# Bidirectional RWKV and retention mixing with a gated convolutional feed-forward network

A Trainium2 kernel in Tile, and a series of changes to it. Each change is traced through the code, then its result is given.

The kernel's large projections multiply float32 data on TensorE by splitting each operand into a high and a low `F32R` part and summing three matmuls in PSUM. `start` forms the modulated inputs and the first projections, `context` and `latent_proj_rw` prepare the recurrent inputs in DRAM tiles, and `retention` handles eight retention heads. For each of eight batches `rw_prep` builds chunked operands, `rw_chain` steps a two-direction state through eight chunks of 64, and `rw_out` normalises and gates the result; the next batch is prepared between the chain and the output of the current one. `mix_out` and `ffn` finish the block. Tile pools give every SBUF and PSUM tile a slot under its tag, and Tile places all the semaphores between the engines.

## The inputs

The reference program's inputs, by name, type and shape:

~~~text
x: float32 [1, 512, 2048]
c: float32 [1, 2048]
ctx: float32 [1, 256, 2048]
c_ctx: float32 [2048]
w_ada: float32 [1, 2048, 12288]
b_ada: float32 [1, 12288]
norm_pre_mix: float32 [1, 2048]
norm_post_mix: float32 [1, 2048]
norm_pre_ffn: float32 [1, 2048]
norm_post_ffn: float32 [1, 2048]
w_in: float32 [1, 2048, 7584]
rw_conv: float32 [1, 3, 3488]
rw_w0: float32 [1, 2, 1024]
rw_w_up: float32 [1, 2, 64, 1024]
rw_a0: float32 [1, 2, 1024]
rw_a_up: float32 [1, 2, 64, 1024]
rw_g_up: float32 [1, 160, 1024]
rw_k_k: float32 [1, 1024]
rw_k_a: float32 [1, 1024]
rw_r_k: float32 [1, 16, 64]
rw_lnx_w: float32 [1, 1024]
rw_lnx_b: float32 [1, 1024]
w_out: float32 [1, 2048, 2048]
ffn_w_gate: float32 [1, 2048, 5632]
ffn_w_up: float32 [1, 2048, 5632]
ffn_conv: float32 [1, 3, 3, 5632]
ffn_conv_b: float32 [1, 5632]
ffn_w_down: float32 [1, 5632, 2048]
~~~

## The kernel

This version passes the check below. Parts that the changes do not touch are left out, as marked.

~~~python
import math
from contextlib import ExitStack
import numpy as np
import concourse.bass as bass
from concourse import mybir
F32 = mybir.dt.float32
F32R = mybir.dt.float32r
AF = mybir.ActivationFunctionType
ALU = mybir.AluOpType
PSUM = bass.MemoryType.PSUM
DRAM = bass.MemoryType.DRAM
D = 2048
KT = D // 128
L = 512
LC = 256
NP = 8
NH = 8
NF = 44
NQ = 4
FQ = NF // NQ
CDEC = math.exp(-0.5)
T_WD, T_AD, T_K, T_V, T_R, T_G0, T_RK, T_RV, T_RQ, T_RG = 16, 17, 0, 8, 18, 26, 27, 35, 43, 51
PK_K, PK_A, PR_K, PLNW, PLNB, PW0, PA0, PNPRE, PNPOST, PFPRE, PFPOST, PCONV, PFCB, PFCW, PBADA = range(15)
PLEN = [NP, NP, NP, NP, NP, 2 * NP, 2 * NP, KT, KT, KT, KT, 28 * 3, NF, NF * 9, 96]
POFF = np.concatenate([[0], np.cumsum(PLEN)]).tolist()
NPAR = POFF[-1]
class Obj:
    pass
def flat(ap):
    return ap.rearrange("p s t -> p (s t)")
class Kernel:
    def __init__(self, tc, a, out):
        self.tc, self.nc, self.a, self.out = tc, tc.nc, a, out
        self.es = ExitStack()
    def pool(self, es, name, bufs=1, **kw):
        return es.enter_context(self.tc.tile_pool(name=name, bufs=bufs, **kw))
    def bank(self):
        return self.ps_rw.tile([128, 512], F32, name="bank")
    def gbank(self):
        return self.ps_g.tile([128, 512], F32, name="gbank")
    def cbank(self):
        return self.ps_c.tile([128, 512], F32, name="cbank" if self.ps_c is not self.ps_rw else "bank")
    def t2(self):
        return self.work.tile([128, 520], F32, name="t2", bufs=10)
    def t4(self):
        return self.work.tile([128, 1024], F32, name="t4", bufs=3)
    def t1(self):
        return self.work.tile([128, 256], F32, name="t1", bufs=2)
    def sv(self):
        return self.work.tile([128, 2, 2, 128], F32, name="sv", bufs=3)
    def w(self):
        return self.work.tile([128, 256], F32, name="w", bufs=3)
    def half(self, src, pool, bufs):
        nc = self.nc
        n, m = src.shape[1:]
        raw = self.wp.tile([128, 8, 128], F32, name="raw", bufs=2)
        nc.sync.dma_start(raw[:, 0:n, 0:m], src)
        hi = pool.tile([128, 8, 128], F32R, name="whi", bufs=bufs)
        lo = pool.tile([128, 8, 128], F32R, name="wlo", bufs=bufs)
        nc.scalar.copy(hi[:, 0:n, 0:m], raw[:, 0:n, 0:m])
        nc.vector.tensor_tensor(lo[:, 0:n, 0:m], raw[:, 0:n, 0:m], hi[:, 0:n, 0:m].bitcast(F32), op=ALU.subtract)
        return hi[:, :, 0:m], lo[:, :, 0:m]
    def weights(self, src, nk):
        for k0 in range(0, nk, 8):
            n = min(8, nk - k0)
            hi, lo = self.half(src[:, k0:k0 + n], self.wp, 2)
            for k in range(n):
                yield k0 + k, hi[:, k], lo[:, k]
    def gemm(self, src, nk, xh, xl):
        m = src.shape[2]
        ps = self.gbank()
        n = xh(0).shape[1]
        o = ps[0:m, 0:n]
        for k, hi, lo in self.weights(src, nk):
            self.nc.tensor.matmul(o, hi, xh(k), start=(k == 0), stop=False)
            self.nc.tensor.matmul(o, hi, xl(k), start=False, stop=False)
            self.nc.tensor.matmul(o, lo, xh(k), start=False, stop=(k == nk - 1))
        return o
    def split(self, src, hi, lo, bias=None):
        nc = self.nc
        if bias is None:
            nc.scalar.copy(hi, src)
            nc.vector.tensor_tensor(lo, src, hi.bitcast(F32), op=ALU.subtract)
        else:
            nc.scalar.activation(hi, src, AF.Identity, bias=bias)
            nc.vector.scalar_tensor_tensor(lo, src, bias, hi.bitcast(F32), op0=ALU.add, op1=ALU.subtract)
    def par(self, i, n=None):
        return self.prm[:, POFF[i]:POFF[i + 1]]
    def run(self):
        nc, a = self.nc, self.a
        with ExitStack() as es:
            self.cp = self.pool(es, "const")
            self.wp = self.pool(es, "weights")
            self.dr = self.pool(es, "dram", space=DRAM)
            self.setup()
            with ExitStack() as es1:
                self.keep = self.pool(es1, "keep")
                self.lo = [[self.keep.tile([128, n], F32, name=f"{c}{n}") for c in ("tw", "ta")] for n in (LC, L)]
                with ExitStack() as es2:
                    self.ps_g = self.pool(es2, "ps_g", bufs=3, space=PSUM)
                    self.ps_rw = self.ps_c = self.pool(es2, "ps_rw", bufs=5, space=PSUM)
                    self.xp = self.pool(es2, "x_lat", side="right", reuse_waits="tile")
                    with ExitStack() as es3:
                        self.xc = self.pool(es3, "x_ctx", side="right", reuse_waits="tile")
                        with ExitStack() as es4:
                            self.sp = self.pool(es4, "start", side="right", reuse_waits="tile")
                            self.start()
# ... lines 108 to 110 left out
                    with ExitStack() as es3:
                        self.work = self.pool(es3, "work_ctx", reuse_waits="tile")
                        self.bw = self.work
                        self.context()
                        self.latent_proj_ret()
                    with ExitStack() as es3:
                        self.rp = self.pool(es3, "ret", reuse_waits="tile")
                        self.latent_gate()
                        for h in range(NH):
                            self.retention(h)
                            self.latent_proj_rw(h)
                with ExitStack() as es2:
                    self.ps_c = self.pool(es2, "ps_c", bufs=4, space=PSUM)
                    self.ps_rw = self.pool(es2, "ps_p", bufs=4, space=PSUM)
                    self.work = self.pool(es2, "work", reuse_waits="tile")
                    bw = [self.pool(es2, f"batch{i}", reuse_waits="tile") for i in range(2)]
                    self.bw = bw[0]
                    B = self.latent(0)
                    for p in range(NP):
                        self.rw_chain(B)
                        old = B
                        if p + 1 < NP:
                            self.bw = bw[(p + 1) % 2]
                            B = self.latent(p + 1)
                        self.rw_out(old)
                        self.ada_rest(p)
            self.ps_g = self.pool(es, "ps_g2", bufs=5, space=PSUM)
            self.ps_rw = self.pool(es, "ps_rw2", bufs=3, space=PSUM)
            with ExitStack() as es1:
                self.fp = self.pool(es1, "ffn_h", reuse_waits="tile")
                with ExitStack() as es2:
                    self.mp = self.pool(es2, "mix", side="right", reuse_waits="tile")
                    self.mix_out()
                with ExitStack() as es2:
                    self.qp = self.pool(es2, "ffn", reuse_waits="tile")
                    self.ffn()
    def const(self, name, pool=None, dtype=F32):
        src = self.a[name]
        t = (pool or self.cp).tile(list(src.shape), dtype, name="c_" + name)
        self.nc.sync.dma_start(t, src)
        return t
    def setup(self):
        nc = self.nc
# ... lines 154 to 157 left out
        self.ones = self.cp.tile([128, 128], F32, name="ones")
        nc.vector.memset(self.ones, 1.0)
        self.eps = self.cp.tile([128, 1], F32, name="eps")
        nc.vector.memset(self.eps, 1e-6)
        self.sc = self.cp.tile([128, KT, 32], F32, name="sc")
        nc.vector.memset(self.sc, 0.0)
        nc.scalar.activation(self.sc[:, :, 0:2], self.cc, AF.Silu)
        self.s1 = self.cp.tile([128, KT, 2], F32, name="s1")
        self.sh1 = self.cp.tile([128, KT, 2], F32, name="sh1")
        self.mod = self.cp.tile([128, 4, KT], F32, name="mod")
        self.conv_w = self.par(PCONV).rearrange("p (t w) -> p t w", w=3)
        self.states = self.dr.tile([NP, 64, 2, 128], F32, name="states")
        self.kv_c = self.dr.tile([2, NP, 128, LC], F32, name="kv_c")
        self.kvr = self.dr.tile([3, NP, 128, L], F32, name="kvr")
        self.ret_s = self.dr.tile([NH, 128, 2, 128], F32, name="ret_s")
        self.ret_t = self.dr.tile([4, NH, 128, L], F32, name="ret_t")
        self.o_mix = self.dr.tile([KT, 128, L], F32, name="o_mix")
    def rw_setup(self):
# ... lines 176 to 184 left out
        self.kah = P.tile([128, NP], F32, name="kah")
        self.kam = P.tile([128, NP], F32, name="kam")
        self.w0h = P.tile([128, 2, NP], F32, name="w0h")
        self.a0h = P.tile([128, 2, NP], F32, name="a0h")
# ... lines 189 to 192 left out
        self.eps12 = P.tile([128, 1], F32, name="eps12")
        nc.vector.memset(self.eps12, 1e-12)
        self.epslnx = P.tile([128, 1], F32, name="epslnx")
        nc.vector.memset(self.epslnx, 64e-5)
        self.sg0 = P.tile([128, L], F32, name="sg0")
        self.sg1 = P.tile([32, L], F32, name="sg1")
    def ada_block(self, pool, src, tag="ada", bufs=3):
        nc = self.nc
        ps = self.bank()
        for k0 in range(0, KT, 4):
            w = pool.tile([128, 4, 256], F32, name=tag, bufs=bufs)
            nc.sync.dma_start(w, src[:, k0:k0 + 4])
            for k in range(4):
                kt = k0 + k
                q = kt % 4
                nc.tensor.matmul(ps[32 * q:32 * q + 32, 0:256], self.sc[:, kt], w[:, k], start=(kt < 4), stop=(kt >= KT - 4))
        t = pool.tile([128, 256], F32, name=tag + "_t", bufs=2)
        nc.scalar.copy(t, ps[:, 0:256])
        pt = self.bank()
        for i in range(2):
            nc.tensor.matmul(pt[:, 2 * i:2 * i + 2], t[:, 128 * i:128 * i + 128], self.sel, start=True, stop=True)
        return pt
    def rstd(self, pool, ss, n, width, name):
        nc = self.nc
        r = pool.tile([128, n], F32, name=name)
        nc.scalar.activation(r, ss, AF.Sqrt, scale=1.0 / width, bias=self.eps)
        nc.vector.reciprocal(r, r)
        return r
    def start(self):
        nc, a, sp = self.nc, self.a, self.sp
        xs, rs = [], []
        for pool, name, n, tag in ((self.xc, "ctxT", LC, "cl"), (self.xp, "xT", L, "xl")):
            ps = self.gbank()
            raw = []
            for k in range(KT):
                t = pool.tile([128, n], F32, name=f"{tag}r{k}", tag=f"{tag}{k}")
                nc.sync.dma_start(t, a[name][:, k])
                sq = sp.tile([128, L], F32, name="sq", bufs=2)[:, 0:n]
                nc.scalar.activation(sq, t, AF.Square)
                nc.tensor.matmul(ps[:, 0:n], self.ones, sq, start=(k == 0), stop=(k == KT - 1))
                raw.append(t)
            xs.append(raw)
            rs.append(self.rstd(sp, ps[:, 0:n], n, D, f"r{n}"))
        b = self.par(PBADA).rearrange("p (m k) -> p m k", m=6)
        npre = self.par(PNPRE)
        tiles = (T_WD, T_AD, T_K, T_V)
        pl = [self.gbank() for _ in range(3)] + [self.bank()]
        pc = [self.bank() for _ in range(2)]
        self.xh, self.xl, self.xch, self.xcl = [], [], [], []
        def mod(k):
            pt = self.ada_block(sp, a["ada1"][k], bufs=5)
            nc.vector.tensor_scalar(self.sh1[:, k], pt[:, 0:2], b[:, 0, k:k + 1], None, op0=ALU.add)
            t = sp.tile([128, 2], F32, name="sc1", bufs=2)
            nc.vector.tensor_scalar(t, pt[:, 2:4], b[:, 1, k:k + 1], 1.0, op0=ALU.add, op1=ALU.add)
            nc.vector.tensor_scalar(self.s1[:, k], t, npre[:, k:k + 1], None, op0=ALU.mult)
            for i, (pool, n, c, his, los) in enumerate(((self.xc, LC, "c", self.xch, self.xcl), (self.xp, L, "x", self.xh, self.xl))):
                y = sp.tile([128, L], F32, name="y", bufs=2)[:, 0:n]
                nc.vector.scalar_tensor_tensor(y, xs[i][k], self.s1[:, k, 1 - i:2 - i], rs[i], op0=ALU.mult, op1=ALU.mult)
                his.append(pool.tile([128, n], F32R, name=f"{c}h{k}"))
                los.append(pool.tile([128, n], F32R, name=f"{c}l{k}", tag=f"{c}l{k}"))
                self.split(y, his[k], los[k], bias=self.sh1[:, k, 1 - i:2 - i])
        mod(0)
        for k in range(KT):
            if k % 8 == 0:
                ws = []
                for i, tile in enumerate(tiles):
                    j = (k // 8) * len(tiles) + i
                    ws.append(self.half(a["w_in"][tile][:, k:k + 8], *((sp, 4) if j % 6 >= 2 else (self.wp, 2))))
            if k + 1 < KT:
                mod(k + 1)
            for i in range(len(tiles)):
                hi, lo = (w[:, k % 8] for w in ws[i])
                for o, xh, xl, first, last in ((pl[i], self.xh[k], self.xl[k], True, True),
                                               (pc[i // 2][:, LC * (i % 2):LC * (i % 2) + LC], self.xch[k], self.xcl[k], i % 2 == 0, i % 2 == 1)):
                    nc.tensor.matmul(o, hi, xh, start=(first and k == 0), stop=False)
                    nc.tensor.matmul(o, hi, xl, start=False, stop=False)
                    nc.tensor.matmul(o, lo, xh, start=False, stop=(last and k == KT - 1))
        for ctx in (True, False):
            for i in range(2):
                self.lora(ctx, i, pc[0][:, LC * i:LC * i + LC] if ctx else pl[i])
            for i in range(2):
                self.rw_store(ctx, i, 0, pc[1][:, LC * i:LC * i + LC] if ctx else pl[2 + i])
    def proj(self, tile, ctx):
        src = self.a["w_g1"] if tile is None else self.a["w_in"][tile]
        if ctx:
            return self.gemm(src, KT, lambda k: self.xch[k], lambda k: self.xcl[k])
        return self.gemm(src, KT, lambda k: self.xh[k], lambda k: self.xl[k])
    def conv3(self, ps, out, ci):
        nc = self.nc
        m, n = out.shape
        w = self.conv_w[0:m, ci]
        nc.scalar.activation(out, ps, AF.Copy, scale=w[:, 1:2])
        nc.vector.scalar_tensor_tensor(out[:, 1:n], ps[:, 0:n - 1], w[:, 0:1], out[:, 1:n], op0=ALU.mult, op1=ALU.add)
        nc.vector.scalar_tensor_tensor(out[:, 0:n - 1], ps[:, 1:n], w[:, 2:3], out[:, 0:n - 1], op0=ALU.mult, op1=ALU.add)
    def ev(self):
        return self.keep.tile([128, L], F32, name="ev", bufs=2)
    def lora(self, ctx, i, ps):
        nc = self.nc
        n = LC if ctx else L
        dst = self.lo[0 if ctx else 1][i]
        if i == 1:
            self.conv3(ps, dst, T_AD)
        else:
            t = self.ev()[:, 0:n]
            self.conv3(ps, t, T_WD)
            nc.scalar.activation(dst, t, AF.Tanh)
    def rw_store(self, ctx, i, p, ps):
        t = self.ev()[:, 0:(LC if ctx else L)]
        self.conv3(ps, t, (T_K, T_V, T_R)[i] + p)
        self.nc.sync.dma_start(self.kv_c[i, p] if ctx else self.kvr[i, p], t)
    def context_proj(self):
        for p in range(1, NP):
            for i in range(2):
                self.rw_store(True, i, p, self.proj((T_K, T_V)[i] + p, True))
        for h in range(NH):
            self.ret_context(h)
    def rw_load(self, ctx, i, groups):
        t = self.bw.tile([128, 8, 64], F32, name="kvr"[i])
        for s0, n, p in groups:
            self.nc.sync.dma_start(flat(t[:, s0:s0 + n]), self.kv_c[i, p] if ctx else self.kvr[i, p])
        return t
    def context(self):
        for b in range(NP // 2):
            B = Obj()
            B.groups = [(0, 4, 2 * b), (4, 4, 2 * b + 1)]
            B.r, B.first = None, True
            B.k, B.v = (self.rw_load(True, i, B.groups) for i in range(2))
            B.tw = lambda d, s0, n: self.lo[0][0][64 * d:64 * d + 64]
            B.ta = lambda d, s0, n: self.lo[0][1][64 * d:64 * d + 64]
            self.rw_prep(B)
            self.rw_chain(B)
    def latent_proj_ret(self):
        nc = self.nc
        for h in range(NH):
            for i, tile in enumerate((T_RK, T_RV, T_RQ, T_RG)):
                t = self.ev()
                nc.scalar.activation(t, self.proj(tile + h, False), AF.Silu if i == 3 else AF.Copy)
                nc.sync.dma_start(self.ret_t[i, h], t)
    def latent_gate(self):
        nc = self.nc
        for tile, m, ci, dst in ((T_G0, 128, T_G0, self.sg0), (None, 32, 27, self.sg1)):
            t = self.ev()[0:m]
            self.conv3(self.proj(tile, False), t, ci)
            nc.scalar.activation(dst, t, AF.Sigmoid)
    def latent_proj_rw(self, p):
        for i in range(3):
            if p or i == 2:
                self.rw_store(False, i, p, self.proj((T_K, T_V, T_R)[i] + p, False))
    def latent(self, p):
        B = Obj()
        B.groups = [(0, 8, p)]
        B.first = False
        B.k, B.v, B.r = (self.rw_load(False, i, B.groups) for i in range(3))
        B.tw = lambda d, s0, n: self.lo[1][0][64 * d:64 * d + 64]
        B.ta = lambda d, s0, n: self.lo[1][1][64 * d:64 * d + 64]
        self.rw_prep(B)
        return B
    def ret_context(self, h):
# ... lines 351 to 361 left out
        vt = self.xc.tile([128, 256], F32, name="rcv", bufs=1)
        nc.scalar.copy(vt, pt[:, 256:512])
        kt = self.xc.tile([128, 512], F32, name="rck", bufs=1)
# ... lines 365 to 376 left out
    def retention(self, h):
        nc, a, rp = self.nc, self.a, self.rp
        if h == 0:
            self.rope = rp.tile([128, 4, L], F32, name="rope")
            nc.sync.dma_start(self.rope, a["rope"])
        dec = rp.tile([128, 896], F32, name="dec", bufs=2)
        nc.sync.dma_start(dec, a["rtab"][h])
        gam = rp.tile([128, 2, L], F32, name="gam", bufs=2)
        nc.sync.dma_start(gam, a["rgam"][h:h + 1].broadcast_to([128, 2, L]))
        st = rp.tile([128, 2, 128], F32, name="rst", bufs=2)
        nc.sync.dma_start(st, self.ret_s[h])
        def ld(i, name):
            t = rp.tile([128, L], F32, name=name, bufs=2)
            nc.sync.dma_start(t, self.ret_t[i, h])
            return t
        v, g = ld(1, "rv"), ld(3, "rg")
        rot = []
        for j, i in enumerate((2, 0)):
            x = ld(i, "rx")
            xs = rp.tile([128, L], F32, name="rxs", bufs=2)
# ... lines 397 to 399 left out
            y = rp.tile([128, L], F32, name="rot", bufs=4)
            nc.vector.tensor_tensor(y, x, self.rope[:, 2 * j], op=ALU.mult)
            t = rp.tile([128, L], F32, name="rtmp", bufs=2)
# ... lines 403 to 406 left out
        qd = rp.tile([128, 2, L], F32, name="qd", bufs=2)
# ... lines 408 to 412 left out
        vt = rp.tile([128, 4, 128], F32, name="rvt", bufs=2)
        nc.scalar.copy(flat(vt), pv)
        pr = []
        for c in range(4):
            ps = self.bank()
            nc.tensor.matmul(ps, k[:, c * 128:(c + 1) * 128], q, start=True, stop=True)
            t = rp.tile([128, L], F32, name="prob", bufs=4)
# ... lines 420 to 426 left out
        sq = rp.tile([128, L], F32, name="rsq", bufs=2)
# ... lines 428 to 430 left out
        sd = rp.tile([128, L], F32, name="rsd", bufs=2)
        nc.scalar.activation(sd, pn, AF.Sqrt, scale=1.0 / 128, bias=self.eps)
        nc.vector.reciprocal(sd, sd)
        o = rp.tile([128, L], F32, name="ro", bufs=2)
# ... lines 435 to 451 left out
    def mix_out(self):
        nc, a, mp = self.nc, self.a, self.mp
        oh, ol = [], []
        for k in range(KT):
            t = mp.tile([128, L], F32, name="om", bufs=2)
            nc.sync.dma_start(t, self.o_mix[k])
            h, l = self.fp.tile([128, L], F32R, name=f"hh{k}"), self.fp.tile([128, L], F32R, name=f"hl{k}")
# ... lines 459 to 461 left out
        acc = mp.tile([128, L], F32, name="acc")
        ys = []
        for c in range(KT):
            ps = self.gemm(a["w_out"][c], KT, lambda k: oh[k], lambda k: ol[k])
            y = mp.tile([128, L], F32, name=f"y{c}")
# ... lines 467 to 472 left out
        self.x1 = self.dr.tile([KT, 128, L], F32, name="x1")
        acc2 = mp.tile([128, L], F32, name="acc2")
        for c in range(KT):
            x = mp.tile([128, L], F32, name="xin", bufs=3)
# ... lines 477 to 484 left out
        self.hh = [self.fp.tile([128, L], F32R, name=f"hh{k}") for k in range(KT)]
        self.hl = [self.fp.tile([128, L], F32R, name=f"hl{k}") for k in range(KT)]
        for c in range(KT):
            t = mp.tile([128, L], F32, name="ht", bufs=3)
            nc.vector.scalar_tensor_tensor(t, ys[c], self.mod[:, 2, c:c + 1], r, op0=ALU.mult, op1=ALU.mult)
            self.split(t, self.hh[c], self.hl[c], bias=self.mod[:, 1, c:c + 1])
    def add_square(self, pool, acc, src, first):
        nc = self.nc
        if first:
            nc.scalar.activation(acc, src, AF.Square)
        else:
            sq = pool.tile([128, L], F32, name="sqs", bufs=2)
            nc.scalar.activation(sq, src, AF.Square)
            nc.vector.tensor_tensor(acc, acc, sq, op=ALU.add)
    def ffn(self):
# ... lines 500 to 503 left out
        for i in range(2):
            gpad = qp.tile([128, 10, 66], F32, name=f"grid{i}")
            nc.gpsimd.memset(gpad, 0.0)
            grids.append(gpad)
        yacc = [qp.tile([128, L], F32, name=f"yf{c}") for c in range(KT)]
        xh, xl = (lambda k: self.hh[k]), (lambda k: self.hl[k])
        ss = qp.tile([128, L], F32, name="ss")
        for q in range(NQ):
            dh = [qp.tile([128, L], F32R, name=f"dh{j}") for j in range(FQ)]
            dl = [qp.tile([128, L], F32R, name=f"dl{j}") for j in range(FQ)]
            for j in range(FQ):
# ... lines 515 to 518 left out
                acc = qp.tile([128, 8, 64], F32, name="cacc", bufs=2)
# ... lines 520 to 523 left out
                s = qp.tile([128, L], F32, name="sil", bufs=2)
                nc.scalar.activation(s, flat(acc), AF.Silu)
                pu = self.gemm(a["w_up_ffn"][f], KT, xh, xl)
                hid = qp.tile([128, L], F32, name="hid", bufs=2)
# ... lines 528 to 540 left out
        for c in range(KT):
            x = qp.tile([128, L], F32, name="xres", bufs=3)
# ... lines 543 to 546 left out
    def rw_prep(self, B):
# ... lines 548 to 550 left out
        for s0, n, p in B.groups:
            B.up[p] = work.tile([128, 4, 128], F32, name="up", bufs=2)
# ... lines 553 to 562 left out
        B.kkn = work.tile([128, 8, 64], F32, name="kkn")
# ... lines 564 to 566 left out
        B.rt = self.bw.tile([128, 2, 8, 128], F32, name="rt")
        B.vt = self.bw.tile([128, 8, 128], F32, name="vt")[64:128]
# ... lines 569 to 599 left out
        B.nt = work.tile([128, 16, 64], F32, name="nt")
        B.lc = self.bw.tile([64, 8, 2, 2], F32, name="lc")
# ... lines 602 to 605 left out
    def rw_dir(self, B, d):
# ... lines 607 to 621 left out
        for s0, n, p in B.groups:
            o = B.lc[:, s0:s0 + n, d] if d == 0 else B.lc[:, s0:s0 + n, d][:, ::-1]
            for h in range(2):
                nc.gpsimd.tensor_copy(o[:, :, h], lend[64 * h:64 * h + 64, s0:s0 + n])
        a = B.sa[d]
        u = self.t2()
        for s0, n, p in B.groups:
            sl = slice(s0 * 64, (s0 + n) * 64)
            nc.scalar.activation(u[:, sl], a[:, sl], AF.Identity, scale=self.kah[:, p:p + 1], bias=self.kam[:, p:p + 1])
        kd = self.t2()
        kdv = kd[:, 0:512].rearrange("p (s t) -> p s t", t=64)
        nc.vector.tensor_tensor(kd[:, 0:512], u[:, 0:512], flat(B.k), op=ALU.mult)
        if not ctx:
            if d == 0:
                B.kd = kd
            else:
                nc.gpsimd.tensor_tensor(B.kd[:, 0:512], B.kd[:, 0:512], kd[:, 0:512], op=ALU.add)
        bk = self.t4().rearrange("p (s c) -> p s c", c=128)
        nc.vector.tensor_tensor(bk[:, :, 64:128], kdv, iinc, op=ALU.mult)
        b = self.t2()
        nc.vector.scalar_tensor_tensor(b[:, 0:512], a[:, 0:512], 1.0, flat(B.kkn), op0=ALU.add, op1=ALU.mult)
        nc.vector.scalar_tensor_tensor(bk[:, :, 0:64], b[:, 0:512].rearrange("p (s t) -> p s t", t=64), -0.5, iinc, op0=ALU.mult, op1=ALU.mult)
        W = 64 if ctx else 128
        xa = self.bw.tile([128, 8, 2, W], F32, name=f"xa{d}")
        B.xa.append(xa)
        own = xa[:, :, 0]
        nc.vector.tensor_tensor(own[:, :, 0:64], B.kkn, lprev, op=ALU.mult)
        if not ctx:
            nc.vector.tensor_tensor(own[:, :, 64:128], B.r, linc, op=ALU.mult)
        bkt = self.bw.tile([128, 8, 128], F32, name=f"bkt{d}")
        B.bkt.append(bkt)
        for q in range(2):
            pt = self.bank()
            for j in range(4):
                nc.tensor.transpose(pt[:, j * 128:(j + 1) * 128], bk[:, 4 * q + j], self.ident)
            nc.scalar.copy(flat(bkt[:, 4 * q:4 * q + 4]), pt)
        nc.vector.tensor_copy(xa[0:64, :, 1], xa[64:128, :, 0])
        ns = 512 // W
# ... lines 660 to 662 left out
        for q in range(8 // ns):
            sl = slice(q * ns, (q + 1) * ns)
            banks = []
            for h in range(2):
                pg = self.bank()
                hr = slice(64 * h, 64 * h + 64)
                for j in range(ns):
                    nc.tensor.matmul(pg[:, j * W:(j + 1) * W], bk[hr, q * ns + j], own[hr, q * ns + j], start=True, stop=True)
                banks.append(pg)
            for h in range(2):
                pv = banks[h].rearrange("p (u c) -> p u c", c=W)
                nc.vector.tensor_tensor(nt[:, sl, h], pv[0:64, :, 0:64], mask[0:64, None, 0:64].broadcast_to([64, ns, 64]), op=ALU.mult)
                if not ctx:
                    nc.vector.tensor_tensor(rb[:, sl, h], pv[0:64, :, 64:128], mask[0:64, None, 64:128].broadcast_to([64, ns, 64]), op=ALU.mult)
                nc.vector.tensor_tensor(xa[64:128, sl, h], pv[64:128], mask[64:128, None, :].broadcast_to([64, ns, W]), op=ALU.mult)
    def rw_solve(self, B):
        nc, work = self.nc, self.work
        z = self.t4()
        for d in range(2):
            rows = slice(64 * d, 64 * d + 64)
            src = B.nt[rows].rearrange("p u (a t) -> p t a u", a=2)
            dst = z[rows].rearrange("p (i j) -> p i j" if d == 0 else "p (j i) -> p i j", i=32)
            nc.vector.transpose(dst.rearrange("p i (a u) -> p i a u", a=2), src)
        zz = z.rearrange("p (i j) -> p i j", i=32)
# ... lines 687 to 692 left out
        B.tt = B.rt.rearrange("p d s (h c) -> p d (s h) c", h=2)
        tx = self.t4().rearrange("p (u c) -> p u c", c=64)
        for d in range(2):
            rows = slice(64 * d, 64 * d + 64)
            byi, byj = z[rows].rearrange("p (i j) -> p i j", i=32), z[rows].rearrange("p (i j) -> p j i", i=32)
            first, other = (byi, byj) if d == 0 else (byj, byi)
            for src, dst in ((first, B.tt[64:128, d]), (other, tx[rows])):
                nc.vector.transpose(dst.rearrange("p u (a t) -> p t a u", a=2), src.rearrange("p t (a u) -> p t a u", a=2))
        c0, c1 = slice(0, 32), slice(32, 64)
        for d in range(2):
            lo, hi = slice(64, 96), slice(96, 128)
            er, ec, pr, oc = (lo, c1, hi, c0) if d == 0 else (hi, c0, lo, c1)
            xr = slice(0, 32) if d == 0 else slice(96, 128)
            p1 = self.bank()
            for u in range(16):
                nc.tensor.matmul(p1[pr, u * 32:(u + 1) * 32], B.nt[xr, u, ec], tx[xr, u, oc], start=True, stop=True)
            v1 = self.t2()
            nc.scalar.copy(v1[pr, 0:512], p1[pr])
            p2 = self.bank()
            for u in range(16):
                nc.tensor.matmul(p2[er, u * 32:(u + 1) * 32], v1[pr, u * 32:(u + 1) * 32], B.tt[pr, d, u, ec], start=True, stop=True)
            nc.gpsimd.memset(B.tt[pr, d, :, oc], 0.0)
            nc.scalar.copy(B.tt[er, d, :, ec], p2[er].rearrange("p (u c) -> p u c", c=32))
    def rw_chain(self, B):
        nc, work = self.nc, self.work
        ctx = B.r is None
        if not ctx:
            B.yb = work.tile([128, 8, 128], F32, name="yb")
        cur = {}
        def load(st, slots, first):
            sv = self.sv()
            for d in range(2):
                nc.gpsimd.tensor_copy(sv[64:128, :, d], B.vt[:, slots[d]][:, None, :].broadcast_to([64, 2, 128]))
            return sv
        nsteps = B.groups[0][1]
        for i in range(nsteps):
            for s0, n, p in B.groups:
                st = s0 + i
                slots = (st, s0 + n - 1 - i)
                if i == 0:
                    sv = load(st, slots, True)
                    if B.first:
                        nc.gpsimd.memset(sv[0:64, 0], 0.0)
                    else:
                        nc.sync.dma_start(sv[0:64, 0], self.states[p])
                else:
                    sv = cur[p]
                pw = self.cbank()
                for d in range(2):
                    for h in range(2):
                        q = slice((2 * d + h) * 64, (2 * d + h + 1) * 64)
                        nc.tensor.matmul(pw[0:64, q], B.xa[d][:, slots[d], h, 0:64], sv[:, 0, d, h * 64:h * 64 + 64], start=True, stop=True)
                w = self.w()
                nc.scalar.copy(w[64:128], pw[0:64, 0:256])
                pu = self.cbank()
                for d in range(2):
                    for h in range(2):
                        q = slice((2 * d + h) * 64, (2 * d + h + 1) * 64)
                        nc.tensor.matmul(pu[0:64, q], B.tt[64:128, d, slots[d] * 2 + h], w[64:128, q], start=True, stop=True)
                nc.vector.tensor_copy(sv[0:64, 1].rearrange("p d c -> p (d c)"), pu[0:64, 0:256])
                last = i == nsteps - 1
                if not (last and not ctx):
                    pn = self.cbank()
                    for d in range(2):
                        for h in range(2):
                            q = slice((2 * d + h) * 64, (2 * d + h + 1) * 64)
                            nc.tensor.matmul(pn[0:64, q], B.bkt[d][:, slots[d], h * 64:h * 64 + 64], sv[:, 1, d, h * 64:h * 64 + 64], start=True, stop=True)
                    t = self.w()[0:64]
                    nc.vector.tensor_tensor(t, pn[0:64, 0:256], sv[0:64, 0].rearrange("p d c -> p (d c)"), op=ALU.add)
                    if last:
                        dst = self.w().rearrange("p (d c) -> p d c", d=2)[0:64]
                    else:
                        nx = load(st + 1, (slots[0] + 1, slots[1] - 1), False)
                        cur[p] = nx
                        dst = nx[0:64, 0]
                    nc.vector.tensor_tensor(dst.rearrange("p d (h c) -> p (d h) c", h=2), t.rearrange("p (u c) -> p u c", c=64),
                                            B.lc[:, st].rearrange("p d h -> p (d h)")[:, :, None].broadcast_to([64, 4, 64]), op=ALU.mult)
                    if last:
                        nc.sync.dma_start(self.states[p], dst)
                if not ctx:
                    py = self.cbank()
                    for d in range(2):
                        rb = B.rt[0:64, d].rearrange("p s (h c) -> p s h c", h=2)
                        for h in range(2):
                            o = py[64 * d:64 * d + 64, h * 64:h * 64 + 64]
                            nc.tensor.matmul(o, B.xa[d][:, slots[d], h, 64:128], sv[:, 0, d, h * 64:h * 64 + 64], start=True, stop=False)
                            nc.tensor.matmul(o, rb[:, slots[d], h], sv[0:64, 1, d, h * 64:h * 64 + 64], start=False, stop=True)
                    for d in range(2):
                        r = slice(64 * d, 64 * d + 64)
                        nc.scalar.copy(B.yb[r, slots[d]], py[r, 0:128])
    def rw_out(self, B):
        nc = self.nc
        p = B.groups[0][2]
        py = self.bank()
        for c in range(8):
            nc.tensor.matmul(py[:, c * 64:(c + 1) * 64], B.yb[:, c], self.ident2, start=True, stop=True)
        y = self.t2()[:, 0:512]
        nc.scalar.copy(y, py)
        pc = self.bank()
        nc.tensor.matmul(pc, self.centre, y, start=True, stop=True)
        sq = self.t2()[:, 0:512]
        nc.scalar.activation(sq, pc, AF.Square)
        pvar = self.bank()
        nc.tensor.matmul(pvar, self.ones_blk, sq, start=True, stop=True)
        sd = self.t2()[:, 0:512]
        nc.scalar.activation(sd, pvar, AF.Sqrt, scale=1.0 / 64, bias=self.epslnx)
        rs = self.t2()[:, 0:512]
        nc.vector.reciprocal(rs, sd)
        yn = self.t2()[:, 0:512]
        nc.vector.scalar_tensor_tensor(yn, pc, self.lnx_w[:, p:p + 1], rs, op0=ALU.mult, op1=ALU.mult)
        bt = self.t2()[:, 0:512]
        nc.vector.scalar_tensor_tensor(bt, B.kd[:, 0:512], self.r_k[:, p:p + 1], flat(B.r), op0=ALU.mult, op1=ALU.mult)
        pb = self.bank()
        nc.tensor.matmul(pb, self.ones_blk, bt, start=True, stop=True)
        bv = self.t2()[:, 0:512]
        nc.vector.tensor_tensor(bv, pb, flat(B.v), op=ALU.mult)
        y3 = self.t2()[:, 0:512]
        nc.vector.scalar_tensor_tensor(y3, yn, self.lnx_b[:, p:p + 1], bv, op0=ALU.add, op1=ALU.add)
        pg = self.bank()
        nc.tensor.matmul(pg, B.up[p][:, 2], self.sg0, start=True, stop=False)
        nc.tensor.matmul(pg, B.up[p][0:32, 3], self.sg1, start=False, stop=True)
        o = self.t2()[:, 0:512]
        nc.vector.tensor_tensor(o, y3, pg, op=ALU.mult)
        nc.sync.dma_start(self.o_mix[p], o)
def _constants():
    f = np.float32
    c = {}
    c["ident"] = np.eye(128, dtype=f)
    c["ident2"] = np.concatenate([np.eye(64)] * 2).astype(f)
    ob = np.kron(np.eye(2), np.ones((64, 64))).astype(f)
    c["ones_blk"] = ob
    c["centre"] = (np.eye(128) - ob / 64).astype(f)
    sel = np.zeros((128, 2), f)
    for q in range(4):
        sel[32 * q, 0] = sel[32 * q + 1, 1] = 1.0
    c["sel"] = sel
    m = np.ones((8, 65), f)
    m[:, 0] = 0
    c["smask"] = np.ascontiguousarray(np.broadcast_to(m.reshape(1, 520), (128, 520)))
    i = np.arange(64)
    cm = np.zeros((128, 2, 128), f)
    for d, (s, t) in enumerate(((i[:, None], i[None]), (i[None], i[:, None]))):
        cm[:, d, 0:64] = np.tile(s < t, (2, 1))
        cm[:, d, 64:] = np.tile(s <= t, (2, 1))
    c["cmask"] = cm
    lg = np.log(1.0 - 2.0 ** (-5.0 - np.arange(NH, dtype=np.float64)))
    pos = np.arange(LC, dtype=np.float64)
    sc = 128.0 ** -0.5
    rd = np.zeros((128, NH, 4), f)
    for h in range(NH):
        fwd, bwd = np.exp((LC - 1 - pos) * lg[h]) * sc, np.exp(pos * lg[h]) * sc
        for k in range(2):
            rd[:, h, k] = fwd[128 * k:128 * k + 128]
            rd[:, h, 2 + k] = bwd[128 * k:128 * k + 128]
    c["rdec"] = rd
    x = np.abs(np.arange(896)[None, :] - 384 - np.arange(128)[:, None])
    c["rtab"] = np.exp(x[None] * lg[:, None, None]).astype(f)
    n = np.arange(L, dtype=np.float64)
    c["rgam"] = np.stack([np.exp((n + 1)[None] * lg[:, None]), np.exp((L - n)[None] * lg[:, None])], 1).astype(f)
    inv = 10000.0 ** (-np.arange(32, dtype=np.float64) / 32)
    t = np.arange(L)
    ar, ac = inv[:, None] * (t // 64)[None], inv[:, None] * (t % 64)[None]
    cos = np.concatenate([np.cos(ar)] * 2 + [np.cos(ac)] * 2)
    sin = np.concatenate([-np.sin(ar), np.sin(ar), -np.sin(ac), np.sin(ac)])
    c["rope"] = np.stack([cos, sin, cos * sc, sin * sc], 1).astype(f)
    return c
def _layout(i):
    def cols(w):
        k, n = w.shape
        return np.ascontiguousarray(w.reshape(k // 128, 128, n // 128, 128).transpose(2, 1, 0, 3))
    def vec(v):
        return v.reshape(-1, 128).T
    a = {}
    a["xT"] = np.ascontiguousarray(i["x"][0].T.reshape(KT, 128, L).transpose(1, 0, 2))
# ... lines 867 to 891 left out
    a["prm"] = np.ascontiguousarray(np.concatenate(parts, 1))
    return a
def kernel(**inputs):
    import concourse.bacc as bacc
# ... lines 896 to 900 left out
    aps = {k: nc.dram_tensor(k, v.shape, mybir.dt.from_np(v.dtype), kind="ExternalInput").ap() for k, v in arrays.items()}
    out = nc.dram_tensor("out", (128, KT, L), F32, kind="ExternalOutput").ap()
    with tile.TileContext(nc) as tc:
        Kernel(tc, aps, out).run()
    r = run_bass_kernel_spmd(nc, [arrays], core_ids=[0])
    return np.ascontiguousarray(r.results[0]["out"].transpose(1, 0, 2).reshape(1, D, L).transpose(0, 2, 1))
~~~

## The check

Each version is built for the chip and then run in the instruction-level simulator with its race detector on. The run must end, and the outputs must be finite and agree with the reference within bounds. A version can fail by a data race (a PSUM bank conflict among them), a semaphore race, a deadlock, NaN or inf, wrong values, a read of memory that it has not written, or a refusal by the build. The simulator fills memory that was never written with NaN and refuses most reads of bytes that still belong to an earlier tile. Tile gives a tile its slot at its first write; tiles of one tag take their slots in the order in which the code first writes them, while other ready work may be reordered; a deadlock over slots is found when the kernel is built.

## Change 1, to the kernel above

~~~diff
--- before.py
+++ after.py
@@ -737,14 +737,14 @@
                         nc.sync.dma_start(sv[0:64, 0], self.states[p])
                 else:
                     sv = cur[p]
-                pw = self.cbank()
+                pw = self.bank()
                 for d in range(2):
                     for h in range(2):
                         q = slice((2 * d + h) * 64, (2 * d + h + 1) * 64)
                         nc.tensor.matmul(pw[0:64, q], B.xa[d][:, slots[d], h, 0:64], sv[:, 0, d, h * 64:h * 64 + 64], start=True, stop=True)
                 w = self.w()
                 nc.scalar.copy(w[64:128], pw[0:64, 0:256])
-                pu = self.cbank()
+                pu = self.bank()
                 for d in range(2):
                     for h in range(2):
                         q = slice((2 * d + h) * 64, (2 * d + h + 1) * 64)
~~~

In `rw_chain`, the tiles `pw` and `pu` are taken from `bank()` instead of `cbank()`, while `pn` and `py` stay on `cbank()`. Two things are to be checked: whether every `pw` and `pu` can get one of the four `ps_p` slots in code order among the banks of `rw_prep`, `rw_out` and `ada_block`, and whether `context()` keeps its tile order in the shared `ps_rw`.

Each `pw` is written by four matmuls and last read by `nc.scalar.copy(w[64:128], pw[0:64, 0:256])`, which stands before the first write of `pu`. `pu` is last read by the `nc.vector.tensor_copy` into `sv[0:64, 1]`, before the next `pw`. The `w` slot that the copy needs is freed by `pu` matmuls, by the multiply with `B.lc` or, after the last step of a context batch, by the store to `self.states[p]`, all earlier in code order. `rw_chain` and `rw_out` take only SBUF tiles from `B`, so no `bank` of `rw_prep` lives into either. `run` places `rw_chain(B)` before `latent(p + 1)`, `rw_out(old)` and `ada_rest(p)`. In code order the chain holds one of the four `ps_p` slots, and every release depends on earlier lines alone.

In the context phase `self.ps_rw = self.ps_c` is one pool of five slots, and `cbank()` picks the name `"bank"` there. A context batch has four steps and two groups, so 24 tiles come as `pw`, `pu`, `pn` under one tag of one pool, whichever method hands them out. Their order is kept.

Verdict: it passes the check.

Result: the version passed the check.

## Change 2, to the kernel above

~~~diff
--- before.py
+++ after.py
@@ -752,7 +752,7 @@
                 nc.vector.tensor_copy(sv[0:64, 1].rearrange("p d c -> p (d c)"), pu[0:64, 0:256])
                 last = i == nsteps - 1
                 if not (last and not ctx):
-                    pn = self.cbank()
+                    pn = self.bank()
                     for d in range(2):
                         for h in range(2):
                             q = slice((2 * d + h) * 64, (2 * d + h + 1) * 64)
@@ -770,7 +770,7 @@
                     if last:
                         nc.sync.dma_start(self.states[p], dst)
                 if not ctx:
-                    py = self.cbank()
+                    py = self.bank()
                     for d in range(2):
                         rb = B.rt[0:64, d].rearrange("p s (h c) -> p s h c", h=2)
                         for h in range(2):
~~~

In `rw_chain`, the tiles `pn` and `py` are taken from `bank()` instead of `cbank()`, while `pw` and `pu` stay on `cbank()`. Two things are to be checked: whether the last reads of `pn` and `py` free their `ps_p` slots without waiting on a later `bank` tile, and whether `pc` in `rw_out` can stay live across `pvar` within the four `ps_p` slots.

A latent batch has eight steps, with seven `pn` and eight `py`. `pn` is last read by the `nc.vector.tensor_tensor` that writes `t`, and this needs one of three `w` slots; earlier ones are freed by the `pu` matmuls and by the multiply with `B.lc`, both on earlier lines. `py` is last read by the two copies into `B.yb`. `yb` has one slot, so the first copy of a batch waits for the previous `rw_out` to read its `yb`, and the `bank` tile written there is an earlier one. In code order `pn` is dead before `py` is written: one slot is held, and no release waits on a later `bank` tile.

In `rw_out`, `py` is dead after `nc.scalar.copy(y, py)`. `pc` is read by the `Square` and by `yn`, and `yn` needs `rs`, `sd` and so `pvar`, the next `bank` tile. The next batch's `pn` and `py` follow in code order and cannot take that slot first. `pb` is written after `yn`. The peak is two of four slots.

Verdict: it passes the check.

Result: the version passed the check.

## Change 3, to the kernel above

~~~diff
--- before.py
+++ after.py
@@ -41,9 +41,11 @@
     def cbank(self):
         return self.ps_c.tile([128, 512], F32, name="cbank" if self.ps_c is not self.ps_rw else "bank")
     def t2(self):
-        return self.work.tile([128, 520], F32, name="t2", bufs=10)
+        return self.work.tile([128, 520], F32, name="t2", bufs=9)
+    def o2(self):
+        return self.work.tile([128, 512], F32, name="o2", bufs=4)
     def t4(self):
-        return self.work.tile([128, 1024], F32, name="t4", bufs=3)
+        return self.work.tile([128, 1024], F32, name="t4", bufs=2)
     def t1(self):
         return self.work.tile([128, 256], F32, name="t1", bufs=2)
     def sv(self):
@@ -120,8 +122,9 @@
                             self.retention(h)
                             self.latent_proj_rw(h)
                 with ExitStack() as es2:
-                    self.ps_c = self.pool(es2, "ps_c", bufs=4, space=PSUM)
-                    self.ps_rw = self.pool(es2, "ps_p", bufs=4, space=PSUM)
+                    self.ps_c = self.pool(es2, "ps_c", bufs=3, space=PSUM)
+                    self.ps_rw = self.pool(es2, "ps_p", bufs=3, space=PSUM)
+                    self.ps_g = self.pool(es2, "ps_m", bufs=2, space=PSUM)
                     self.work = self.pool(es2, "work", reuse_waits="tile")
                     bw = [self.pool(es2, f"batch{i}", reuse_waits="tile") for i in range(2)]
                     self.bw = bw[0]
@@ -198,7 +201,7 @@
         self.sg1 = P.tile([32, L], F32, name="sg1")
     def ada_block(self, pool, src, tag="ada", bufs=3):
         nc = self.nc
-        ps = self.bank()
+        ps = self.gbank()
         for k0 in range(0, KT, 4):
             w = pool.tile([128, 4, 256], F32, name=tag, bufs=bufs)
             nc.sync.dma_start(w, src[:, k0:k0 + 4])
@@ -208,7 +211,7 @@
                 nc.tensor.matmul(ps[32 * q:32 * q + 32, 0:256], self.sc[:, kt], w[:, k], start=(kt < 4), stop=(kt >= KT - 4))
         t = pool.tile([128, 256], F32, name=tag + "_t", bufs=2)
         nc.scalar.copy(t, ps[:, 0:256])
-        pt = self.bank()
+        pt = self.gbank()
         for i in range(2):
             nc.tensor.matmul(pt[:, 2 * i:2 * i + 2], t[:, 128 * i:128 * i + 128], self.sel, start=True, stop=True)
         return pt
@@ -783,35 +786,35 @@
     def rw_out(self, B):
         nc = self.nc
         p = B.groups[0][2]
-        py = self.bank()
+        py = self.gbank()
         for c in range(8):
             nc.tensor.matmul(py[:, c * 64:(c + 1) * 64], B.yb[:, c], self.ident2, start=True, stop=True)
-        y = self.t2()[:, 0:512]
+        y = self.o2()[:, 0:512]
         nc.scalar.copy(y, py)
-        pc = self.bank()
+        pc = self.gbank()
         nc.tensor.matmul(pc, self.centre, y, start=True, stop=True)
-        sq = self.t2()[:, 0:512]
+        sq = self.o2()[:, 0:512]
         nc.scalar.activation(sq, pc, AF.Square)
-        pvar = self.bank()
+        pvar = self.gbank()
         nc.tensor.matmul(pvar, self.ones_blk, sq, start=True, stop=True)
-        sd = self.t2()[:, 0:512]
+        sd = self.o2()[:, 0:512]
         nc.scalar.activation(sd, pvar, AF.Sqrt, scale=1.0 / 64, bias=self.epslnx)
-        rs = self.t2()[:, 0:512]
+        rs = self.o2()[:, 0:512]
         nc.vector.reciprocal(rs, sd)
-        yn = self.t2()[:, 0:512]
+        yn = self.o2()[:, 0:512]
         nc.vector.scalar_tensor_tensor(yn, pc, self.lnx_w[:, p:p + 1], rs, op0=ALU.mult, op1=ALU.mult)
-        bt = self.t2()[:, 0:512]
+        bt = self.o2()[:, 0:512]
         nc.vector.scalar_tensor_tensor(bt, B.kd[:, 0:512], self.r_k[:, p:p + 1], flat(B.r), op0=ALU.mult, op1=ALU.mult)
-        pb = self.bank()
+        pb = self.gbank()
         nc.tensor.matmul(pb, self.ones_blk, bt, start=True, stop=True)
-        bv = self.t2()[:, 0:512]
+        bv = self.o2()[:, 0:512]
         nc.vector.tensor_tensor(bv, pb, flat(B.v), op=ALU.mult)
-        y3 = self.t2()[:, 0:512]
+        y3 = self.o2()[:, 0:512]
         nc.vector.scalar_tensor_tensor(y3, yn, self.lnx_b[:, p:p + 1], bv, op0=ALU.add, op1=ALU.add)
-        pg = self.bank()
+        pg = self.gbank()
         nc.tensor.matmul(pg, B.up[p][:, 2], self.sg0, start=True, stop=False)
         nc.tensor.matmul(pg, B.up[p][0:32, 3], self.sg1, start=False, stop=True)
-        o = self.t2()[:, 0:512]
+        o = self.o2()[:, 0:512]
         nc.vector.tensor_tensor(o, y3, pg, op=ALU.mult)
         nc.sync.dma_start(self.o_mix[p], o)
 def _constants():
~~~

`ada_block` and `rw_out` move to `gbank()`, `rw_out` takes its SBUF tiles from a new four-slot `o2`, `t2` and `t4` lose a slot each, and the later PSUM pools become 3, 3 and 2. Two things are to be checked: whether nine `t2` slots cover the tiles live together with `B.kd`, and whether `ada_block` in `start` always finds a free `gbank` slot beside `pl`.

`B.kd = kd` holds a `t2` tile from `rw_dir` until `bt` in `rw_out`, and `latent(p + 1)` precedes `rw_out(old)`, so two are held. Beside them the printed lines of `rw_dir` take `u`, the second direction's `kd` and `b`, while the nine tiles of `rw_out` move to `o2`. `self.work` is opened only after `self.start()`, so `t2` plays no part in `start`.

There `pl` takes three `gbank` tiles, and `ps_g` has `bufs=3`. Slots go at the first write, in code order. `mod(0)` and `mod(1)` each write and free `ps` and `pt`; then the matmuls at `k` = 0 write `pl[0]`, `pl[1]` and `pl[2]`. All three slots stay held until `lora` and `rw_store` read them after `k` = 15.

At `k` = 1, `mod(2)` writes `ps` in `ada_block`, which needs a fourth slot. `ps` waits for a `pl` tile; `pl` waits for its matmuls at `k` = 2, which read `self.xh[2]`; `self.xh[2]` is written in `mod(2)` from `pt`, which comes from `ps`. The circle is closed.

Verdict: it deadlocks.

Result: the version deadlocked.

~~~text
DeadlockException: Deadlock detected!
Tile gbank_423 (needed by I-426, InstMatmult from kernel.py::211) is waiting for a slot of tag 'gbank' (without tag= or offset=, a tile's tag is its name) of pool 'ps_g' (bufs=3); all of that tag's slots are held by gbank_277, gbank_278, gbank_279.
Tile ada_500 (needed by I-501, InstDMACopy from kernel.py::207) is waiting for a slot of tag 'ada' (without tag= or offset=, a tile's tag is its name) of pool 'start' (bufs=5); all of that tag's slots are held by ada_424, ada_430, ada_436, ada_442, ada_494.
Tile raw_1518 (needed by I-1519, InstDMACopy from kernel.py::59) is waiting for a slot of tag 'raw' (without tag= or offset=, a tile's tag is its name) of pool 'weights' (bufs=2); all of that tag's slots are held by raw_925, raw_931.
[cut]
~~~
